# A change to a kernel

A Trainium2 kernel in Tile. Each change is traced through the code before it is run; then its result is given, and at the end why.

## The inputs

From the reference program:

~~~python
D_MODEL = 1024
BATCH = 1
SEQ = 256
DEPTH = 2
GRID_W = 64
CTX_LEN = 256
HEAD_DIM = 64
GQA_HEADS = 8
GQA_KV_HEADS = 2
GQA_GROUP = GQA_HEADS // GQA_KV_HEADS
NA_HEADS = 8
NA_KH = 8
NA_KW = 16
MLA_HEADS = 8
MLA_NOPE = 64
MLA_ROPE = 32
MLA_V = 64
MLA_KV_RANK = 256
N_BRANCH = 3
D_FF = 4 * D_MODEL
Q_BLOCK = 128
ROPE_THETA = 10000.0
EPS = 1e-6
IN_SIZES = (
    GQA_HEADS * HEAD_DIM,
    GQA_KV_HEADS * HEAD_DIM,
    GQA_KV_HEADS * HEAD_DIM,
    NA_HEADS * HEAD_DIM,
    NA_HEADS * HEAD_DIM,
    NA_HEADS * HEAD_DIM,
    MLA_HEADS * (MLA_NOPE + MLA_ROPE),
    MLA_KV_RANK,
    MLA_ROPE,
    N_BRANCH * D_MODEL,
)
W_IN_COLS = sum(IN_SIZES)
kernel_name = 'hybrid_gqa_natten_mla_dit_block'
_drawn_inputs = setup_inputs
def setup_inputs(seed: int = 0) -> dict:
    key = jax.random.key(seed)
    ks = jax.random.split(key, 24)
    d = D_MODEL
    def nrm(k, shape, scale):
        return jax.random.normal(k, shape, jnp.float32) * scale
    def gain(k, shape):
        return 1.0 + 0.01 * jax.random.normal(k, shape, jnp.float32)
    return {
        'x': nrm(ks[0], (BATCH, SEQ, d), 1.0),
        'c': nrm(ks[1], (BATCH, d), 1.0),
        'ctx': nrm(ks[2], (BATCH, CTX_LEN, d), 1.0),
        'c_ctx': nrm(ks[3], (d,), 1.0),
        'w_mod': nrm(ks[4], (DEPTH, d, 6 * d), 0.5 * d ** -0.5),
        'b_mod': nrm(ks[5], (DEPTH, 6 * d), 0.02),
        'norm1_g': gain(ks[6], (DEPTH, d)),
        'norm2_g': gain(ks[7], (DEPTH, d)),
        'w_in': nrm(ks[8], (DEPTH, d, W_IN_COLS), d ** -0.5),
        'gqa_q_norm': gain(ks[9], (DEPTH, HEAD_DIM)),
        'gqa_k_norm': gain(ks[10], (DEPTH, HEAD_DIM)),
        'na_rpb': nrm(ks[11], (DEPTH, NA_HEADS, 2 * NA_KH - 1, 2 * NA_KW - 1), 0.1),
        'mla_kv_norm': gain(ks[12], (DEPTH, MLA_KV_RANK)),
        'mla_w_uk': nrm(ks[13], (DEPTH, MLA_KV_RANK, MLA_HEADS * MLA_NOPE), MLA_KV_RANK ** -0.5),
        'mla_w_uv': nrm(ks[14], (DEPTH, MLA_KV_RANK, MLA_HEADS * MLA_V), MLA_KV_RANK ** -0.5),
        'w_o_gqa': nrm(ks[15], (DEPTH, GQA_HEADS * HEAD_DIM, d), (GQA_HEADS * HEAD_DIM) ** -0.5),
        'w_o_na': nrm(ks[16], (DEPTH, NA_HEADS * HEAD_DIM, d), (NA_HEADS * HEAD_DIM) ** -0.5),
        'w_o_mla': nrm(ks[17], (DEPTH, MLA_HEADS * MLA_V, d), (MLA_HEADS * MLA_V) ** -0.5),
        'w_out': nrm(ks[18], (DEPTH, d, d), d ** -0.5),
        'w_mlp1': nrm(ks[19], (DEPTH, d, D_FF), d ** -0.5),
        'w_mlp2': nrm(ks[20], (DEPTH, D_FF, d), D_FF ** -0.5),
        'final_norm_g': gain(ks[21], (d,)),
    }
def setup_inputs(seed=0):
    import zlib
    import numpy as np
    out = dict(_drawn_inputs(seed))
    spreads = {}
    factors = {'norm1_g': 8.0,
     'norm2_g': 8.0,
     'gqa_q_norm': 8.0,
     'gqa_k_norm': 8.0,
     'na_rpb': 8.0,
     'mla_kv_norm': 8.0,
     'mla_w_uk': 2.716,
     'final_norm_g': 5.491}
    for name, (base, spread) in spreads.items():
        noise = np.random.default_rng([zlib.crc32(name.encode()), seed]).standard_normal(out[name].shape)
        drawn = base * np.exp(spread * noise) if base else spread * noise
        out[name] = __import__('jax').numpy.asarray(drawn.astype(out[name].dtype))
    for name, factor in factors.items():
        out[name] = (out[name] * factor).astype(out[name].dtype)
    return out
~~~

## The kernel

This version passes the check below. Parts that the changes do not touch are left out, as marked.

~~~python
import heapq
from contextlib import ExitStack
import numpy as np
import concourse.bass as bass
import concourse.tile as tile
from concourse import mybir
from concourse.masks import make_identity
F32 = mybir.dt.float32
F32R = mybir.dt.float32r
AF = mybir.ActivationFunctionType
ALU = mybir.AluOpType
AX = mybir.AxisListType
PSUM = bass.MemoryType.PSUM
P = 128
D = 1024
KC = 8
NLAT = 256
# ... lines 18 to 21 left out
EPS = 1e-6
# ... lines 23 to 25 left out
SH1, SC1, G1, SH2, SC2, G2 = range(6)
# ... lines 27 to 33 left out
GQ_ORDER = [0, 4, 1, 5, 2, 6, 3, 7]
O_COND = 0
O_N1 = 16
O_N2 = O_N1 + 16
O_KV = O_N2 + 16
O_BM = O_KV + 4
O_END = O_BM + 96
RAW = 3
SPLIT = 3
SLOTS = 41
BR = {"N": NA, "L": ML, "G": GA}
SEQ = (
    "start more4 yL c2 v1 c7 c0 c3 c4 c1 raw2 k1 c6 c5 k2 q1 w rope q0 q3 less v0 k0 ckv q2 attn yN l1 k3 l0 gG7 "
    "l3 l2 a2 w crow gG1 sN gN5 gG3 w gL2 yG raw1 a1 w w w oN3 a0 gL5 raw4 w oN0 w gN4 w gL3 at raw1 gN0 gG2 w "
    "gL6 oN2 oL0 w w gG4 gN7 w less gL1 gN3 gL0 raw6 w gN1 gG5 oG1 w w sL oN1 w oL1 sG oG0 gG0 w gN6 oG2 w gN2 "
    "gL4 gL7 oL2 loadx oL3 gG6 oG3 W more5 norm w M",
    "w q0 rope v0 q1 yN q2 ckv k0 v1 k2 w w w a0 w k1 k3 drop attn w q3 w a2 gN4 yL l0 l1 gL1 w a1 w w gG5 w gG1 "
    "l2 w l3 gG6 gN3 gL6 sN oN3 oN2 oL1 gL0 gG0 more1 gG2 gN0 at yG gL3 gL2 gN7 gN1 gN5 oL0 gL7 gN2 oN0 sL raw4 "
    "oG2 oN1 gG3 oG3 gL5 gL4 gG7 oG1 oG0 gG4 oL3 gN6 sG oL2 norm W M",
)
def it(name, *args, keys=()):
    return (name, args, list(keys))
def mix(items, extra, every=1):
    out, n, extra = [], 0, list(extra)
    for i in items:
        out.append(i)
        if i[2]:
            n += 1
            if extra and n % every == 0:
                out.append(extra.pop(0))
    assert not extra, len(extra)
# ... lines 65 to 67 left out
def word(l, w, wms):
    def tm(name, i=0):
        a = () if name == "ckv" else (i,)
        return it(name, l, *a, keys=[("tm", l, name, i, h) for h in range(2)])
    n = int(w[1]) if w[1:].isdigit() else None
    if w[0] == "c" and n is not None:
        return [it("wmc", l, n, keys=[("modc", l, n, h) for h in range(2)])]
    if w == "w":
        return [wms.pop(0)]
    if w[0] in "qk" and n is not None:
# ... lines 78 to 80 left out
    if w[0] == "a" and n is not None:
        return [tm("ga", n)]
    if w[0] == "l" and n is not None:
        return [it("ml", l, n, keys=[("t", l, "mlq", n), ("ukv", l, n)])]
    if w == "ckv":
        return [tm("ckv")]
    if w == "rope":
        return [it("rope", l, keys=[("rope", l, i) for i in range(3)])]
    if w == "at":
# ... lines 90 to 96 left out
    if w == "norm":
        return [it("norm", l, SC2, SH2)]
    if w == "W":
        return [it("wout", l, c, j, keys=[("wout", l, c)] if j == 0 else []) for j in halves_of(l) for c in range(KC)]
    if w == "M":
# ... lines 102 to 104 left out
    return [it(w, *(() if w in ("start", "less", "loadx", "crow", "drop") else (l,)))]
def mlp(l, wms):
# ... lines 107 to 116 left out
    out += [it("norm", l + 1, SC1, SH1), it("more", 6)]
# ... lines 118 to 121 left out
    out.append(it("less"))
# ... lines 123 to 139 left out
def schedule():
    wms = [it("wm", l, part, kc, keys=[("mod", l, part, kc)])
           for l, part in [(0, p) for p in (G1, SC2, SH2, G2)] + [(1, p) for p in (SC1, SH1, G1, SC2, SH2, G2)]
# ... lines 143 to 151 left out
def key_size(k):
    if k[0] == "rope":
# ... lines 154 to 157 left out
def in_cols(name, i):
# ... lines 159 to 162 left out
    if name == "ckv":
# ... lines 164 to 172 left out
    if name == "rope":
# ... lines 174 to 177 left out
def host_tile(k, a):
# ... lines 179 to 181 left out
    if kind == "modc":
        _, _, c, h = k
        w = a["w_mod"][l][512 * h:512 * (h + 1)]
        w = np.concatenate([w[:, p * D + c * P:p * D + (c + 1) * P] for p in (SC1, SH1)], axis=1)
        return rows(w, 4)
    if kind == "mod":
        _, _, part, c = k
        return a["w_mod"][l][:, part * D + c * P:part * D + (c + 1) * P].T
# ... lines 190 to 224 left out
SL_W, SL_E, SL_G = 0.5, 10.0, 13.0
SL_M = 15.0
ANY = True
COLD = 9.0
# ... lines 229 to 235 left out
class Lender:
# ... lines 237 to 240 left out
    def give(self, thing):
        self.free.append(thing)
# ... lines 243 to 249 left out
WHOLE, WHOLE_F, HALF, HALF_R = "whole", "whole_f", "half", "half_r"
class Arena(Lender):
# ... lines 252 to 274 left out
    def give(self, s):
        if s.parent is None:
            self.free.append(s.home)
            return
        what = s.parent[0]
        s.parent[1] += 1
        self.halves[what].append(s)
        if s.parent[1] == 2:
            self.halves[what] = [o for o in self.halves[what] if o.parent is not s.parent]
            self.free.append(s.home)
# ... lines 285 to 287 left out
class Banks(Lender):
# ... lines 289 to 299 left out
    def give(self, b):
        self.used[b.kind] -= 1
        self.free.append(b)
class Window(Lender):
# ... lines 304 to 311 left out
    def give(self, thing):
        self.used -= 1
class Planner:
# ... lines 315 to 317 left out
        self.now, self.seq = 0.0, 0
# ... lines 319 to 323 left out
    def at(self, t, fn):
# ... lines 325 to 336 left out
    def give(self, lender, thing):
        lender.give(thing)
        self.serve(lender)
# ... lines 340 to 391 left out
        for e, cost, fn in choices:
# ... lines 393 to 407 left out
    def run(self):
        while self.events:
            self.now = self.events[0][0]
            while self.events and self.events[0][0] <= self.now + 1e-9:
# ... lines 412 to 418 left out
def v2_(n):
    return 0.07 + n * 0.00065
class Leaf:
    def __init__(self, prog, n, pairs):
        self.prog, self.n, self.pairs = prog, n, pairs
    def done(self):
        self.n -= 1
        if self.n == 0:
            for lender, thing in self.pairs:
                self.prog.pl.give(lender, thing)
# ... lines 429 to 431 left out
    def wait(self):
        for e in self.evs:
            yield ("wait", e)
class Prog:
    def __init__(self, tc, aps):
# ... lines 437 to 442 left out
        self.pl = Planner()
        self.evs = {}
    def nm(self, s):
        self.uid += 1
        return f"{s}_{self.uid}"
# ... lines 448 to 451 left out
    def set(self, *key):
        self.pl.set(self.ev(*key))
    def fork(self, gen, pri=None):
        self.spawn(gen, self.cur[0], self.cur[1] if pri is None else pri)
    def spawn(self, gen, order, pri=1):
# ... lines 457 to 465 left out
        self.pl.spawn(g(), order, pri)
    def wait(self, *key):
        yield ("wait", self.ev(*key))
    def slot(self, n):
        return (yield ("get", self.arena, n))
    def free(self, *slots):
        for s in slots:
            self.pl.give(self.arena, s)
    def bank(self, kind="mm"):
        return (yield ("get", self.banks, kind))
    def unbank(self, b):
        self.pl.give(self.banks, b)
    def act(self, n, fn, slack=0.0):
        yield ("act", a_(n), fn, slack)
    def dve(self, n, fn, slack=0.0):
        yield ("dve", v_(n), fn, slack)
    def dve2(self, n, fn, slack=0.0):
        yield ("dve", v2_(n), fn, slack)
    def needs(self, name, args):
# ... lines 485 to 492 left out
        if name == "ckv":
            return [HALF] * 2 + [WHOLE] * 2
        if name == "rope":
# ... lines 496 to 512 left out
        if name == "norm":
            return [HALF] * 4 + [WHOLE] * KC
        if name == "loadx":
# ... lines 516 to 518 left out
        if name == "crow":
# ... lines 520 to 522 left out
        if name == "attn":
# ... lines 524 to 533 left out
    def take(self, mem, kind=WHOLE):
        for i, (k, s) in enumerate(mem):
            if k == kind:
                return mem.pop(i)[1]
        raise KeyError(kind)
    def take_pair(self, mem, n):
        if n == T:
            s = self.take(mem)
            return s, s.ap[:, 0, :], s.ap[:, 1, :]
        s = self.take(mem, HALF_R)
        return s, s.ap[:, :n], s.ap[:, n:2 * n]
    def dma_thread(self):
        nc = self.nc
        for i, k in enumerate(self.keys):
            r = yield ("get", self.raw, None)
            n = key_size(k)
# ... lines 550 to 556 stand in the diff
        nc = self.nc
        yield from self.transfer(n)
        if self.keys[i][0] in ("mod", "modc"):
            self.raws[i] = r
            self.set("w", i)
            return
        pair = yield ("get", self.split, None)
        hi, lo = pair[0], pair[1]
        yield from self.act(n, lambda: nc.scalar.copy(hi[:, :n], r[0][:, :n]), SL_W)
        yield from self.dve(n, lambda: nc.vector.tensor_tensor(lo[:, :n], r[0][:, :n], hi[:, :n].bitcast(F32),
# ... lines 567 to 579 left out
    def give_raw(self, r):
        if r[1] is not None and not self.keep_more:
            self.free(r[1])
        else:
            self.pl.give(self.raw, r)
    def it_raw(self, n, mem):
        for _ in range(n):
            s = self.take(mem, WHOLE_F)
            self.pl.give(self.raw, (s.ap.rearrange("p a b -> p (a b)"), s))
    def release(self, keys):
        for k in keys:
            i = self.index[k]
            self.leaf[i] -= 1
            if self.leaf[i] == 0:
                pair = self.spl.pop(i)
                if len(pair) == 2 or self.keep_more:
                    self.pl.give(self.split, pair)
                else:
                    self.free(*pair[2])
    def it_more(self, n, mem):
        self.keep_more = True
        for _ in range(n):
            s = [self.take(mem) for _ in range(2)]
            hi, lo = (x.ap.rearrange("p a b -> p (a b)") for x in s)
            self.pl.give(self.split, (hi, lo, s))
    def it_less(self, mem):
        yield from self.wait("less", self.less_n)
# ... lines 607 to 611 left out
        for r in [r for r in self.raw.free if r[1] is not None]:
# ... lines 613 to 619 left out
    def acc(self, out, a, b):
# ... lines 621 to 636 left out
    def wcols(tl, n, w, c0=0, cw=None, off=0):
        cw = w if cw is None else cw
        return [tuple(x[:, off + k * w + c0:off + k * w + c0 + cw] for x in tl[:2]) for k in range(n)]
    def hcols(self, h, j):
        out = []
        for c in range(KC):
            r = slice(0, h.n) if j is None else slice(j * NLAT, (j + 1) * NLAT)
            evs = h.ev[c][:h.n // NLAT] if j is None else [h.ev[c][j]]
# ... lines 645 to 649 left out
    def hilo(self, hi, lo, src, n, scale=None, slack=0.0):
        nc = self.nc
        if scale is None:
            yield from self.act(n, lambda: nc.scalar.copy(hi, src), slack)
            yield from self.dve(n, lambda: nc.vector.tensor_tensor(lo, src, hi.bitcast(F32), ALU.subtract), slack)
        else:
            yield from self.act(n, lambda: nc.scalar.activation(hi, src, AF.Copy, scale=scale), slack)
            yield from self.dve(n, lambda: nc.vector.scalar_tensor_tensor(lo, src, scale, hi.bitcast(F32),
                                                                          ALU.mult, ALU.subtract), slack)
    def mod_tile(self, l, part):
        if (l, part) not in self.mod:
            self.mod[(l, part)] = self.pool_c.tile([P, KC, 2], F32, tag=f"mod{part}", bufs=2, name=self.nm("mod"))
        return self.mod[(l, part)]
    def it_wmc(self, l, c, mem):
# ... lines 664 to 667 left out
        bank = yield from self.bank("sm")
        ps = bank.ap
        for h, i in enumerate(idx):
            yield ("wait", self.ev("w", i))
            w = self.raws.pop(i)
            def fn():
                for g in range(4):
                    nc.tensor.matmul(ps[32 * g:32 * g + 32, 0:256], self.cond32[:, 4 * h + g, :],
                                     w[0][:, g * 256:(g + 1) * 256], start=h == 0, stop=h == 1,
                                     tile_position=(0, 32 * g))
            yield ("pe", 0.5, fn)
            self.give_raw(w)
        s = yield ("get", self.wmt, None)
        yield from self.act(256, lambda: nc.scalar.copy(s[:, 0:256], ps[:, 0:256]))
        def sel():
            for i in range(2):
                nc.tensor.matmul(ps[:, 256 + 2 * i:258 + 2 * i], s[:, i * P:(i + 1) * P], self.sel, start=True, stop=True)
        yield ("pe", 0.32, sel)
        self.pl.give(self.wmt, s)
        A, B = self.mod_tile(l, SC1), self.mod_tile(l, SH1)
        o = O_BM + l * 48
        def fin():
            nc.vector.tensor_scalar(A[:, c, :], ps[:, 256:258], self.bm1[:, c:c + 1],
                                    self.cc[:, O_N1 + l * 8 + c:O_N1 + l * 8 + c + 1], ALU.add, ALU.mult)
            nc.vector.tensor_scalar(B[:, c, :], ps[:, 258:260], self.cc[:, o + SH1 * 8 + c:o + SH1 * 8 + c + 1],
                                    None, ALU.add)
        yield ("dve", 0.2, fin)
        self.unbank(bank)
        self.set("modc", c)
    def it_crow(self, mem):
        nc = self.nc
        rows = [self.take(mem, WHOLE_F) for _ in range(2)]
        self.crow = [x.ap.rearrange("p a b -> p (a b)") for x in rows]
# ... lines 701 to 703 left out
        for j in range(2):
            for h in range(2):
                bank = yield from self.bank("sm")
                def fn():
                    for k in range(4):
                        nc.tensor.matmul(bank.ap[:, k * P:(k + 1) * P],
                                         self.cond[:, 4 * h + k, j:j + 1].broadcast_to([P, P]), self.ident,
                                         start=True, stop=True)
                yield ("pe", 0.443, fn)
                yield from self.act(512, lambda: nc.scalar.copy(self.crow[j][:, h * 512:(h + 1) * 512], bank.ap))
                self.unbank(bank)
        self.set("crow")
    def keep_warm(self):
        nc, pl = self.nc, self.pl
        yield ("sleep", 2.0)
        while not self.ending and pl.now < 2000:
            if pl.busy["pe"] <= pl.now - IDLE and not pl.pend["pe"] and self.banks.free:
                def fn():
                    if self.banks.free:
                        nc.tensor.matmul(self.banks.free[0].ap[:, 0:256], self.zero,
                                         self.zero[:, 0:1].broadcast_to([P, 256]), start=True, stop=True)
                yield ("pe", 0.112, fn)
            else:
                yield ("sleep", 0.1)
    def cond_ready(self):
        yield ("sleep", 4.6)
# ... lines 730 to 733 left out
    def it_wm(self, l, part, fc, mem):
# ... lines 735 to 737 left out
        yield from self.wait("crow")
        w = self.raws.pop(i)
        nj = 2 if (l + 1 < DEPTH or part in (SC1, SH1)) else 1
        if (l, part) not in self.wm_acc:
            self.wm_acc[(l, part)] = [KC, self.pool_c.tile([P, KC, 2, 2], F32, tag=f"wa{part}", name=self.nm("wa"))]
        acc = self.wm_acc[(l, part)]
        for j in range(nj):
            for h in range(2):
                r = slice(h * 512, (h + 1) * 512)
                yield ("dve", 0.73, lambda: nc.vector.tensor_tensor_reduce(
                    self.junk, w[0][:, r], self.crow[j][:, r], 1.0, 0.0, ALU.mult, ALU.add,
                    accum_out=acc[1][:, fc, j, h:h + 1]), SL_M)
# ... lines 750 to 752 left out
        acc[0] -= 1
        if acc[0]:
            return
        m = self.mod_tile(l, part)[:, :, 0:nj]
        t = acc[1][:, :, 0:nj, :]
        def fin():
            bm = self.cc[:, O_BM + (l * 6 + part) * 8:O_BM + (l * 6 + part) * 8 + 8]
            nc.vector.tensor_tensor(m, t[:, :, :, 0], t[:, :, :, 1], ALU.add)
            nc.vector.tensor_tensor(m, m, bm.unsqueeze(2).broadcast_to([P, KC, nj]), ALU.add)
            if part in (SC1, SC2):
                o = (O_N1 if part == SC1 else O_N2) + l * 8
                g = self.cc[:, o:o + 8].unsqueeze(2).broadcast_to([P, KC, nj])
                nc.vector.scalar_tensor_tensor(m, m, 1.0, g, ALU.add, ALU.mult)
            elif part == G1:
                nc.vector.tensor_scalar(m, m, 0.5, None, ALU.mult)
        yield ("dve", 0.4, fin, SL_E)
        self.set("mod", l, part)
    def stat(self, st, c, x, n, pos):
        nc = self.nc
        nb = self.nb[st[:-1]]
        acc = nb.acc[:, pos:pos + n]
        if c == 0:
            yield from self.act(n, lambda: nc.scalar.activation(acc, x, AF.Square))
            self.set("stat", st, 0)
            return
        last = c == KC - 1
        if c > 1:
            yield from self.wait("sq", st, c - 1)
        q = yield ("get", nb.sq, None)
        self.set("sq", st, c)
        yield from self.act(n, lambda: nc.scalar.activation(q[:, :n], x, AF.Square))
        yield from self.wait("stat", st, c - 1)
        if last:
            self.st_last[st] = q
        else:
# ... lines 788 to 822 stand in the diff
    def norm_buffers(self, mem, key):
        nb = self.nb[key] = self.H()
        nb.slots = [self.take(mem, HALF) for _ in range(4)]
        nb.acc = nb.slots[0].ap
        nb.sq = Lender([x.ap for x in nb.slots[1:]])
    def new_h(self, mem, n, users):
        h = self.H()
        h.n = n
        h.slots = []
# ... lines 832 to 839 left out
    def it_norm(self, l, sc, sh, mem):
        n = NLAT if (l == 1 and sc == SC2) else T
        first = sc == SC1
# ... lines 843 to 851 left out
        self.free(*self.nb.pop((l, sc)).slots)
    def norm_half(self, l, sc, sh, h, j):
        nc = self.nc
        st, nb = (l, sc, j), self.nb[(l, sc)]
        rb = yield from self.rstd_rows(st, NLAT, j * NLAT)
        yield from self.wait("mod", l, sc)
        yield from self.wait("mod", l, sh)
        A, B = self.mod_tile(l, sc), self.mod_tile(l, sh)
        left = Leaf(self, KC, [(self.banks, rb)])
        r = slice(j * NLAT, (j + 1) * NLAT)
        def chunk(c):
            s = yield ("get", nb.sq, None)
            t, x = s[:, :NLAT], self.xh[j][c]
            a, b = A[:, c, j:j + 1], B[:, c, j:j + 1]
            hi, lo = h.hi(c)[:, r], h.lo(c)[:, r]
            yield from self.dve(NLAT, lambda: nc.vector.scalar_tensor_tensor(t, x, a, rb.ap[:, :NLAT], ALU.mult, ALU.mult),
                                0.7 * c)
            left.done()
            yield from self.act(NLAT + 100, lambda: nc.scalar.activation(hi, t, AF.Identity, bias=b))
            yield from self.dve(NLAT, lambda: nc.vector.scalar_tensor_tensor(lo, t, b, hi.bitcast(F32),
                                                                             ALU.add, ALU.subtract))
            self.pl.give(nb.sq, s)
            self.pl.set(h.ev[c][j])
        for c in range(KC):
            self.fork(chunk(c), 0)
        if sc == SC1 and j == 1:
# ... lines 878 to 880 left out
    def it_start(self, mem):
# ... lines 882 to 884 left out
        self.hs[(0, SC1)] = h
        self.set("h", 0, SC1)
# ... lines 887 to 892 left out
        st = (0, SC1, 0)
        self.norm_buffers(mem, (0, SC1))
        def sq(c):
            yield from self.wait("x", 0, c)
            yield from self.stat(st, c, self.x[c], T, 0)
        xslots = self.xslots
        for c in range(KC):
            self.fork(sq(c), 0)
        rb = yield from self.rstd_rows(st, T, 0)
        left = Leaf(self, KC, [(self.banks, rb)])
        def chunk(c):
            x, hi, lo = self.x[c], h.hi(c), h.lo(c)
            yield from self.dve(T, lambda: nc.vector.tensor_tensor(x, x, rb.ap, ALU.mult), 0.7 * c)
            left.done()
            yield from self.wait("modc", c)
            A, B = self.mod_tile(0, SC1), self.mod_tile(0, SH1)
# ... lines 909 to 916 stand in the diff
        for c in range(KC):
            self.fork(chunk(c), 0)
        for c in range(KC):
            yield ("wait", h.ev[c][1])
        self.free(*own, *xslots, *self.nb.pop((0, SC1)).slots)
    def load_x(self, mem, i):
        nc = self.nc
        self.xslots, self.x = [], []
        for c in range(KC):
# ... lines 926 to 935 left out
    def it_loadx(self, mem):
        self.load_x(mem, 1)
        yield ("sleep", 0.0)
    def project(self, keys, n, after):
        l = keys[0][1]
        yield from self.wait("h", l, SC1)
        h = self.hs[(l, SC1)]
# ... lines 943 to 945 left out
        bank = yield from self.bank()
        yield from self.acc(bank.ap[:, :n], self.wcols(w[0], KC, P), ms)
# ... lines 948 to 950 left out
    def stack_q(self, key, n, scale, bank, mem):
# ... lines 952 to 955 left out
        def hi():
            for s in range(2):
                if scale is None:
                    nc.scalar.copy(a[s][ROWS[s]], bank.ap[ROWS[s], :n])
                else:
                    nc.scalar.activation(a[s][ROWS[s]], bank.ap[ROWS[s], :n], AF.Copy, scale=scale)
        def lo():
            for s in range(2):
                h = a[s][ROWS[s]].bitcast(F32)
                if scale is None:
                    nc.vector.tensor_tensor(a[s][ROWS[1 - s]], bank.ap[ROWS[s], :n], h, ALU.subtract)
                else:
                    nc.vector.scalar_tensor_tensor(a[s][ROWS[1 - s]], bank.ap[ROWS[s], :n], scale, h,
                                                   ALU.mult, ALU.subtract)
        yield ("act", 2 * a_(n), hi, SL_E)
        yield ("dve", 2 * v_(n), lo, SL_E)
        self.unbank(bank)
        self.qk[key], self.stacked[key] = [slot], a
        self.set(*key)
    def stack_k(self, key, bank, mem):
# ... lines 976 to 991 left out
        self.unbank(bank)
        yield ("any", (("dve", 2 * v2_(T), lambda: twice(False)), ("act", 2 * a_(T), lambda: twice(True))), SL_E)
# ... lines 994 to 999 left out
    def it_nak(self, l, p, mem):
        yield from self.project([("t", l, "nak", p)], T, lambda bank: self.stack_k(("nak", l, p), bank, mem))
        if (l, p) == (0, 2):
            self.set("less", 0)
    def tok_major(self, keys, toks, after):
        l = keys[0][1]
        yield from self.wait("h", l, SC1)
        h = self.hs[(l, SC1)]
        w = yield from self.weights(keys)
        ws = self.wcols(w[0], 4, 256) + self.wcols(w[1], 4, 256)
        for i in range(0, len(toks), 2):
# ... lines 1011 to 1013 left out
            for j in range(2):
                yield from self.acc(bank.ap[:, j * 256:(j + 1) * 256], ms[j], ws)
# ... lines 1016 to 1018 left out
    def v_evac(self, key, t0, bank, ps, mem):
        s = self.take(mem)
        v = s.ap.rearrange("p a b -> p (a b)").rearrange("p (t q x d) -> p (t q) x d", t=2, q=2, x=4)
        src = ps.rearrange("p t (q j d) -> p (t q) j d", q=2, j=2)
        yield from self.hilo(v[:, :, 0:4:3, :], v[:, :, 1:3, :], src, 512, None, SL_E)
        self.unbank(bank)
        self.vals[key + (t0,)] = s
        self.set(*key, t0)
    def it_nav(self, l, i, mem):
        yield from self.tok_major([("tm", l, "nav", i, h) for h in range(2)], range(4),
                                  lambda t0, bank, ps: self.v_evac(("v", l, NA, i), t0, bank, ps, mem))
    def it_ckv(self, l, mem):
        nc = self.nc
        ss = self.pool_c.tile([P, 4], F32, tag="ss4", bufs=1, name=self.nm("ss4"))
        banks = []
        def after(t0, bank, ps):
            s = self.take(mem, HALF)
            r = s.ap
            for j in range(2):
                yield from self.act(256, lambda: nc.scalar.activation(r[:, j * 256:(j + 1) * 256], ps[:, j, :],
                                                                      AF.Square, accum_out=ss[:, t0 + j:t0 + j + 1]))
            banks.append((t0, bank, ps, r, s))
            if len(banks) == 2:
                self.fork(self.ckv_norm(l, ss, banks, mem), 0)
        yield from self.tok_major([("tm", l, "ckv", 0, h) for h in range(2)], range(4), after)
    def ckv_norm(self, l, ss, banks, mem):
        nc = self.nc
        yield ("act", 1.5, lambda: nc.scalar.activation(ss, ss, AF.Sqrt, bias=self.eps, scale=1.0 / 256))
        yield ("dve", 0.1, lambda: nc.vector.reciprocal(ss, ss))
        rows = {}
        for t0, bank, ps, r, s in banks:
            for j in range(2):
                t = t0 + j
                rows[t] = r[:, j * 256:(j + 1) * 256]
                yield from self.dve(256, lambda: nc.vector.tensor_scalar(rows[t], ps[:, j, :], ss[:, t:t + 1], None,
                                                                         ALU.mult))
            self.unbank(bank)
        self.ckv = []
# ... lines 1057 to 1070 left out
    def it_rope(self, l, mem):
        nc = self.nc
        yield from self.wait("h", l, SC1)
# ... lines 1074 to 1141 left out
    def it_ml(self, l, p, mem):
# ... lines 1143 to 1147 left out
        bank = yield from self.bank()
# ... lines 1149 to 1156 left out
        yield from self.wait("ckv", l)
        bank = yield from self.bank()
# ... lines 1159 to 1232 left out
    def ga_prep(self, l):
# ... lines 1234 to 1240 left out
        for i, (ty, t, x, nh, s) in enumerate(rows):
            sq = (t1, t2)[i % 2][:, :nh * 64]
# ... lines 1243 to 1385 left out
    def job(self, l, g, qt, qleaf):
# ... lines 1387 to 1389 left out
        bank = yield from self.bank("sc")
# ... lines 1391 to 1401 left out
        sm = self.pool_c.tile([P, 6], F32, tag="sm", bufs=8, name=self.nm("sm"))
# ... lines 1403 to 1406 left out
        elif br == NA:
            h = 2 * g["p"] + s
            yield from self.wait("bias", l, h)
# ... lines 1410 to 1434 left out
        def scale(act):
# ... lines 1436 to 1452 left out
        bank = yield from self.bank("pt")
        ps = bank.ap
# ... lines 1455 to 1477 left out
    def pv(self, l, g):
# ... lines 1479 to 1482 left out
        bank = yield from self.bank("pv")
        ps = bank.ap[:, 0:NLAT]
# ... lines 1485 to 1487 left out
        for k0 in range(0, nk, 2):
            def fn():
                for k in (k0, k0 + 1):
                    mm(ps, v[o + k], hi[:, k, :], start=k == 0, stop=False)
                    mm(ps, v[o + k], lo[:, k, :], start=False, stop=k == nk - 1)
# ... lines 1493 to 1528 left out
    def it_gate(self, l, b, f, mem):
        nc = self.nc
        n = T if l == 0 else NLAT
        def after(bank):
            s = self.take(mem, HALF)
            yield from self.act(n, lambda: nc.scalar.activation(s.ap[:, :n], bank.ap[:, :n], AF.Tanh,
                                                                scale=0.5), SL_E)
# ... lines 1536 to 1588 left out
        bank = yield from self.bank()
# ... lines 1590 to 1602 left out
    def resid(self, l, c, js, bank, g, st, dst=None):
# ... lines 1604 to 1639 left out
    def mlp_act(self, l, q, j, bank, n, mem):
        nc = self.nc
        rs = self.take(mem, HALF)
# ... lines 1643 to 1647 left out
        yield from self.dve(n, lambda: nc.vector.tensor_tensor(r, r, r, ALU.mult), SL_E)
        yield from self.dve(n, lambda: nc.vector.tensor_tensor(lo, r, hi.bitcast(F32), ALU.subtract), SL_E)
        self.free(rs)
        self.u[(l, q, j)] = (hi, lo, s)
        self.set("u", l, q, j)
    def it_mlp2(self, l, q, c, half, mem):
        n = T if (l == 0 and half is None) else NLAT
        keys = [("mlp2", l, q, c)]
        uses = 1 if half is None else len(halves_of(l))
        w = yield from self.weights(keys, uses)
        r = slice(0, n) if half is None else slice(half * NLAT, (half + 1) * NLAT)
# ... lines 1659 to 1662 left out
        bank = yield from self.bank()
        ms = [lambda j=j: hidden(j) for j in range(8)]
        yield from self.acc(bank.ap[:, :n], self.wcols(w[0], KC, P), ms)
        self.release(keys)
        k = self.u_left.setdefault((l, q), KC * (1 if half is None else len(halves_of(l))))
        self.u_left[(l, q)] = k - 1
        if k == 1:
            self.free(*[self.u.pop((l, q, j))[2] for j in range(8)])
        if half == 1 and c == KC - 1:
            self.set("less", self.less_n)
        yield from self.wait("mod", l, G2)
        if half is not None:
# ... lines 1675 to 1681 left out
            self.fork(self.resid(l, c, [half], bank, self.mod_tile(l, G2),
                                 (l + 1, SC1), dst))
        else:
            self.fork(self.resid(l, c, list(range(n // NLAT)), bank, self.mod_tile(l, G2), None))
    def it_xtok(self, l, mem):
        nc = self.nc
        self.xt = [[self.take(mem, HALF).ap for _ in range(2)] for _ in range(2)]
        yield from self.wait("stat", (l, SC2, 0), KC - 1)
        for t in range(2):
            for hf in range(2):
                bank = yield from self.bank("sm")
                def tr():
                    for c in range(4):
                        nc.tensor.transpose(bank.ap[:, c * P:(c + 1) * P],
                                            self.xh[0][4 * hf + c][:, t * P:(t + 1) * P], self.ident)
# ... lines 1697 to 1700 left out
                self.unbank(bank)
                self.set("xt", t, hf)
    def it_final(self, l, mem):
# ... lines 1704 to 1706 left out
        self.fss = self.pool_c.tile([P, 2, 4], F32, tag="fss", name="fss")
# ... lines 1708 to 1711 left out
        for hf in range(2):
            bank = yield from self.bank("sm")
            def fn():
                for k in range(4):
                    nc.tensor.matmul(bank.ap[:, k * P:(k + 1) * P], m[:, 4 * hf + k, 0:1].broadcast_to([P, P]),
                                     self.ident, start=True, stop=True)
            yield ("pe", 0.95, fn)
            o = self.g2row[hf]
            yield from self.act(512, lambda: nc.scalar.copy(o, bank.ap), SL_E)
            self.unbank(bank)
            self.set("g2row", hf)
    def it_mlp2k(self, l, ks, mem):
# ... lines 1724 to 1727 left out
        if ks[0] == 0:
            self.accs = []
            for _ in range(4):
                self.accs.append((yield from self.bank("acc")))
        last = ks[-1] == 31
        if last:
            self.ending = True
            yield ("act", 1.4, lambda: nc.scalar.activation(self.warm, self.eps, AF.Sqrt))
        for t in range(2):
            for hf in range(2):
# ... lines 1738 to 1743 left out
                if last:
                    self.fork(self.last_sum(l, t, hf, out), 0)
        self.release(keys)
        for k in ks:
            self.free(self.u.pop((l, k // 8, k % 8))[2])
    def last_sum(self, l, t, hf, bank):
# ... lines 1750 to 1753 left out
        yield from self.dve(512, lambda: nc.vector.tensor_tensor(tmp, bank.ap, self.g2row[hf], ALU.mult))
        self.unbank(bank)
        yield from self.wait("xt", t, hf)
        yield from self.dve(512, lambda: nc.vector.tensor_tensor(x, x, tmp, ALU.add))
        yield ("act", 0.66, lambda: nc.scalar.activation(tmp, x, AF.Square, accum_out=ss[:, hf:hf + 1]))
        self.pl.give(self.ftmp, tmp)
        if hf == 0:
            yield ("dve", 0.1, lambda: nc.vector.tensor_scalar(ss[:, 2:3], ss[:, 0:1], 1.0 / D, EPS, ALU.mult, ALU.add))
            self.set("fss", t)
        else:
            yield from self.wait("fss", t)
            yield ("act", 0.2, lambda: nc.scalar.activation(ss[:, 3:4], ss[:, 1:2], AF.Sqrt, bias=ss[:, 2:3],
                                                            scale=1.0 / D))
            yield ("dve", 0.1, lambda: nc.vector.reciprocal(ss[:, 3:4], ss[:, 3:4]))
            self.set("frs", t)
        yield from self.dve(512, lambda: nc.vector.tensor_tensor(x, x, self.fgain[hf], ALU.mult), 0.5)
        yield from self.wait("frs", t)
        if hf:
            yield ("dve", 0.4, lambda: nc.vector.tensor_scalar(x, x, ss[:, 3:4], None, ALU.mult))
        else:
            yield from self.act(512, lambda: nc.scalar.activation(x, x, AF.Copy, scale=ss[:, 3:4]))
        eng = nc.sync if hf else nc.scalar
        eng.dma_start(self.a["out"][t * P:(t + 1) * P, hf * 512:(hf + 1) * 512], x)
    def consts(self):
        nc, c = self.nc, self.pool_c
        self.cc = c.tile([P, O_END], F32, tag="cc", name="cc")
        nc.scalar.dma_start(self.cc, self.a["cols"])
        tb = self.tb = c.tile([P, 384], F32, tag="tb", name="tb")
        self.tab_c = tb[:, 0:128].rearrange("p (t d) -> p t d", t=2)
        self.tab_s = tb[:, 128:256].rearrange("p (t d) -> p t d", t=2)
        self.ml_c = tb[:, 256:320].rearrange("p (t d) -> p t d", t=2)
# ... lines 1785 to 1792 stand in the diff
        self.zero = c.tile([P, P], mybir.dt.bfloat16, tag="zero", name="zero")
        nc.gpsimd.memset(self.zero, 0.0)
        self.sel = c.tile([P, 2], F32, tag="sel", name="sel")
        nc.vector.tensor_reduce(self.sel, self.ident.rearrange("p (g j) -> p j g", g=4)[:, 0:2, :], AX.X, ALU.add)
        self.bm1 = c.tile([P, KC], F32, tag="bm1", name="bm1")
        nc.vector.tensor_scalar(self.bm1, self.cc[:, O_BM + SC1 * 8:O_BM + SC1 * 8 + 8], 1.0, None, ALU.add)
        self.cond = c.tile([P, KC, 2], F32, tag="cond", name="cond")
        cv = self.cc[:, O_COND:O_COND + 16]
        e = c.tile([P, 16], F32, tag="sig", name="sig")
        nc.scalar.activation(e, cv, AF.Exp, scale=-1.0)
        nc.vector.tensor_scalar(e, e, 1.0, None, ALU.add)
        nc.vector.reciprocal(e, e)
        nc.vector.tensor_tensor(self.cond, cv.rearrange("p (k j) -> p k j", j=2),
                                e.rearrange("p (k j) -> p k j", j=2), ALU.mult)
    def ga_tables(self, l):
        nc, c = self.nc, self.pool_c
        self.ga_c = c.tile([P, 2, 2, 64], F32, tag="gac", name=self.nm("gac"))
        self.ga_s = c.tile([P, 2, 2, 64], F32, tag="gas", name=self.nm("gas"))
        self.ga_g = c.tile([P, 128], F32, tag="gag", name=self.nm("gag")).rearrange("p (y d) -> p y d", y=2)
        yield from self.wait("tabs")
        yield ("hw", 0.45, lambda: nc.scalar.dma_start(self.ga_g.rearrange("p y d -> p (y d)"), self.a["gains"][:, l * 128:(l + 1) * 128]))
        yield ("sleep", 2.0)
        yield ("dve", 1.5, lambda: self.ga_table_ops(l), SL_G)
    def ga_table_ops(self, l):
        nc = self.nc
        for ty, s in ((0, S_A), (1, 1.0)):
            g = self.ga_g[:, ty, :]
            if s != 1.0:
                nc.vector.tensor_scalar(g, g, s, None, ALU.mult)
            for t in range(2):
                nc.vector.tensor_tensor(self.ga_c[:, ty, t, :], self.tab_c[:, t, :], g, ALU.mult)
                nc.vector.tensor_tensor(self.ga_s[:, ty, t, 0:32], self.tab_s[:, t, 0:32], g[:, 32:64], ALU.mult)
                nc.vector.tensor_tensor(self.ga_s[:, ty, t, 32:64], self.tab_s[:, t, 32:64], g[:, 0:32], ALU.mult)
# ... lines 1826 to 1831 left out
    def dense(self):
        for n, (name, args, keys) in enumerate(self.items):
# ... lines 1834 to 1837 left out
            if gen is None:
                continue
            if name in ("start", "attn", "ysplit", "norm", "loadx", "less", "final", "xtok", "gatr", "crow", "drop"):
                self.spawn(gen, n, 0 if name in ("start", "norm", "final", "gatr") else 1)
                continue
            yield ("get", self.window, None)
            def body(gen=gen):
                yield from gen
                self.pl.give(self.window, None)
            self.spawn(body(), n, 0 if name == "wmc" else 1)
    def build(self, es):
        tc, nc = self.tc, self.nc
        es.enter_context(tc.manual_schedule())
        self.pool_c = es.enter_context(tc.tile_pool(name="const", bufs=1))
        pool = es.enter_context(tc.tile_pool(name="main", bufs=1))
        psum = es.enter_context(tc.tile_pool(name="psum", bufs=1, space=PSUM))
# ... lines 1854 to 1856 left out
        self.arena = Arena(lambda i, dt: pool.tile([P, 2, T], dt, tag=f"s{i}", name=self.nm("s")), SLOTS)
# ... lines 1858 to 1860 left out
        self.mod, self.wm_acc, self.st_last = {}, {}, {}
        self.qk, self.stacked, self.vals, self.bias, self.bias_n = {}, {}, {}, {}, {}
        self.ysp, self.ysp_leaf, self.gt, self.m, self.msp, self.msp_slots = {}, {}, {}, {}, {}, {}
        self.nb, self.y, self.yleaf = {}, {}, {}
# ... lines 1865 to 1868 left out
        self.pl.busy["hw"] = 0.55
        self.pl.at(0.55, lambda: None)
# ... lines 1871 to 1875 left out
        self.pl.run()
_INS = ["xT", "cols", "tabs", "gains", "fgain", "bias", "wts"]
def host_arrays(a):
# ... lines 1879 to 1889 left out
    gains = np.broadcast_to(gains[None, :], (P, 256))
    fgain = np.broadcast_to(a["final_norm_g"][None, :], (P, D))
# ... lines 1892 to 1919 left out
    return {"xT": xT, "cols": cols, "tabs": tabs, "gains": gains, "fgain": fgain, "bias": b, "wts": wts}
def kernel(**inputs):
# ... lines 1922 to 1930 left out
    aps["out"] = nc.dram_tensor("out_0_dram", (NLAT, D), F32, kind="ExternalOutput").ap()
# ... lines 1932 to 1936 left out
~~~

## The check

Each version is built for the chip and then run in the instruction-level simulator with its race detector on. The run must end, and the outputs must be finite and agree with the reference within bounds. A version can fail by a data race, a semaphore race, a deadlock, NaN or inf, wrong values, a read of memory that it has not written, or a refusal by the build. The simulator fills memory that was never written with NaN and refuses most reads of bytes that still belong to an earlier tile. Tile gives a tile its slot at its first write; tiles of one tag take their slots in the order in which the code first writes them, while other ready work may be reordered; a deadlock over slots is found when the kernel is built. The race detector takes semaphore waits and drains, with what follows from them, as order. Queue order serves between TensorE's matmuls and transposes, except in the row-tile case below; on another engine it does not order a compute instruction's write after an earlier compute instruction's read, whatever the distance. It also counts as data races, when nothing orders them, two engines on one PSUM bank and 32-partition quadrant, reads included; two matmuls from different row tiles of one tiling mode into one bank and quadrant; and two Pool instructions in which different Q7 cores both read or both write the same 16 partitions, the cores being counted from each operand's start partition. A wait on an engine's compute instruction covers its earlier compute instructions. Most reads of SBUF or PSUM bytes last written under another tensor's name are refused, padding included.

## Change 1, to the kernel above

~~~diff
--- before.py
+++ after.py
@@ -550,7 +550,7 @@
             yield ("hw", 0.475, lambda: nc.sync.dma_start(r[0][:, :n], self.a["wts"][i, :, :n]), 1.5)
             self.spawn(self.arrive(i, r, n), i)
     def transfer(self, n):
-        yield ("sleep", 0.65)
+        yield ("sleep", 1.2)
         yield ("dma", n * (1.25e-3 if n > 512 else 1.45e-3), lambda: None)
         yield ("sleep", 1.2)
     def arrive(self, i, r, n):
@@ -788,35 +788,18 @@
             yield from self.dve(n, lambda: nc.vector.tensor_tensor(acc, acc, q[:, :n], ALU.add))
             self.pl.give(nb.sq, q)
         self.set("stat", st, c)
-    def rstd(self, st, n, pos):
-        nc = self.nc
-        yield from self.wait("stat", st, KC - 3)
-        yield ("act", 1.4, lambda: nc.scalar.activation(self.warm, self.eps, AF.Sqrt))
+    def rstd_rows(self, st, n, pos):
+        nc = self.nc
         yield from self.wait("stat", st, KC - 1)
         bank = yield from self.bank("sm")
-        ps = bank.ap
+        ps = bank.ap[:, :n]
         q, nb = self.st_last.pop(st), self.nb[st[:-1]]
         def fn():
-            for t in range(n // P):
-                nc.tensor.matmul(ps[:, t:t + 1], nb.acc[:, pos + t * P:pos + (t + 1) * P], self.ones[:, 0:1],
-                                 start=True, stop=False)
-                nc.tensor.matmul(ps[:, t:t + 1], q[:, t * P:(t + 1) * P], self.ones[:, 0:1], start=False, stop=True)
-        yield ("pe", 0.4 * (n // P), fn)
+            nc.tensor.matmul(ps, self.mean.broadcast_to([P, P]), nb.acc[:, pos:pos + n], start=True, stop=False)
+            nc.tensor.matmul(ps, self.mean.broadcast_to([P, P]), q[:, :n], start=False, stop=True)
+        yield ("pe", 2 * 4 * n / 2400.0, fn)
         self.pl.give(nb.sq, q)
-        rs = self.pool_c.tile([P, 4], F32, tag="rs", bufs=2, name=self.nm("rs"))[:, :n // P]
-        yield ("act", 0.2, lambda: nc.scalar.activation(rs, ps[:, :n // P], AF.Sqrt, bias=self.eps, scale=1.0 / D))
-        yield ("dve", 0.1, lambda: nc.vector.reciprocal(rs, rs))
-        self.unbank(bank)
-        return rs
-    def rstd_rows(self, st, n, pos):
-        nc = self.nc
-        rs = yield from self.rstd(st, n, pos)
-        bank = yield from self.bank("sm")
-        def fn():
-            for t in range(n // P):
-                nc.tensor.matmul(bank.ap[:, t * P:(t + 1) * P], rs[:, t:t + 1].broadcast_to([P, P]), self.ident,
-                                 start=True, stop=True)
-        yield ("pe", 0.11 * (n // P), fn)
+        yield from self.dve(n, lambda: nc.vector.tensor_scalar(ps, ps, EPS, -0.5, ALU.add, ALU.mult))
         return bank
     class H:
         pass
@@ -909,8 +892,8 @@
             def affine():
                 for j in range(2):
                     r = slice(j * NLAT, (j + 1) * NLAT)
-                    nc.vector.tensor_scalar(x[:, r], x[:, r], A[:, c, j:j + 1], B[:, c, j:j + 1], ALU.mult, ALU.add)
-            yield ("dve", 2 * v2_(NLAT), affine)
+                    nc.scalar.activation(x[:, r], x[:, r], AF.Identity, bias=B[:, c, j:j + 1], scale=A[:, c, j:j + 1])
+            yield ("act", 0.85, affine)
             yield from self.hilo(hi, lo, x, T)
             for j in range(2):
                 self.pl.set(h.ev[c][j])
@@ -1785,8 +1768,8 @@
         self.ml_s = tb[:, 320:384].rearrange("p (t d) -> p t d", t=2)
         self.ident = c.tile([P, P], F32, tag="ident", name="ident")
         make_identity(nc, self.ident)
-        self.ones = c.tile([P, 1], F32, tag="ones", name="ones")
-        nc.gpsimd.memset(self.ones, 1.0)
+        self.mean = c.tile([P, 1], F32, tag="mean", name="mean")
+        nc.gpsimd.memset(self.mean, 1.0 / D)
         self.eps = c.tile([P, 1], F32, tag="eps", name="eps")
         nc.gpsimd.memset(self.eps, EPS)
         self.warm = c.tile([P, 1], F32, tag="warm", name="warm")
~~~

### Trace

1. The diff, hunk by hunk.
 - `transfer`: the first sleep goes from 0.65 to 1.2. No buffer is named.
 - `rstd` is removed and merged into `rstd_rows`. One "sm" bank instead of two; the `rs` tag is gone; two matmuls use `self.mean`; a VectorE `tensor_scalar` works in place on PSUM.
 - `affine` in `it_start` moves from VectorE to ScalarE, with `scale=A[:, c, j:j + 1]` and `bias=B[:, c, j:j + 1]`.
 - `consts`: the tile `ones` (1.0) becomes `mean` (1.0 / D), same [P, 1] size.

2. Hunk 1: can a longer sleep break order? `yield ("sleep", 1.2)` only moves the planner's clock, so the order in which instructions are emitted may shift. The load itself, `nc.sync.dma_start(r[0][:, :n], ...)`, is unchanged, and Tile generates the semaphores from tile accesses. `arrive` still begins with `yield from self.transfer(n)`. This affects the plan only. A slot deadlock from a different order cannot be excluded by arithmetic on the printed lines, but no resource count changed here.

3. Hunk 2, operands of the matmuls. `self.mean.broadcast_to([P, P])` is a stationary [128, 128] fp32 operand with step 0; `nb.acc[:, pos:pos + n]` is the moving operand. At the start stage n = T = 512 and pos = 0: output `ps = bank.ap[:, :512]`, 2048 bytes, exactly one bank. In `norm_half`, n = 256 and pos = 0 or 256: output 1024 bytes. The first matmul has `start=True, stop=False` and the second `start=False, stop=True`, over the same columns and partitions, so the second one adds. That matches the PSUM accumulation rule in the Trainium skill.

4. Are the inputs written? `nb.acc` gets chunk 0's square from `stat` with c = 0, then chunks 1 to 6 through the `tensor_tensor` add. At c = 7 (`last`) the square stays in q, kept as `self.st_last[st] = q`, and `set("stat", st, 7)` follows. `rstd_rows` waits on `("stat", st, KC - 1)`, which is 7. So acc + q is the sum of all eight squares, and the contraction over 128 partitions times 1/1024 gives the mean square, ms, on every output partition. The value in `ps` is the right one up to here.

5. Who writes `mean`? `nc.gpsimd.memset(self.mean, 1.0 / D)` in `consts`, under that name. 1/1024 is exact in fp32. The printed lines hold no other use of `self.ones` or of `self.rstd`; uses in left-out lines cannot be judged.

6. The removed blocks. `yield from self.wait("stat", st, KC - 3)` was only there to place the warm-up Sqrt; the event is still set. The `rs` tile had its only printed use there. `self.warm` and `self.eps` are still allocated, and `it_mlp2k` and `ckv_norm` still use them. The bank formerly released inside `rstd` no longer exists; the remaining one is returned and released through `Leaf(self, KC, [(self.banks, rb)])` after eight `done()` calls. Bank pressure falls.

7. What does the new evacuation compute? The line is `nc.vector.tensor_scalar(ps, ps, EPS, -0.5, ALU.add, ALU.mult)`. The form is (in op0 s1) op1 s2, as `nc.vector.tensor_scalar(ss[:, 2:3], ss[:, 0:1], 1.0 / D, EPS, ALU.mult, ALU.add)` elsewhere shows. So the bank holds (ms + 1e-6) * -0.5. The removed code gave 1/sqrt(ms + eps). Is there a later root or reciprocal? The next line is `return bank`, and the consumers multiply directly: `nc.vector.tensor_tensor(x, x, rb.ap, ALU.mult)` and the `scalar_tensor_tensor(t, x, a, rb.ap[:, :NLAT], ALU.mult, ALU.mult)`. Nothing repairs it. Normalisation becomes multiplication by -ms/2, so a row of rms r leaves with rms about r^3/2. This is wrong on every schedule.

8. Finite or overflowing? Run magnitudes.
 - Start: x rms 1, so ms is about 1 and the factor is -0.5. `norm1_g` is near 8, so h has rms about 4.
 - Attention branches: weights of unit gain, v near 4, the MLA value near 8 through `mla_kv_norm`. With half gates and G1 of std about 0.3, x becomes rms roughly 2.
 - Norm 2, layer 0: ms about 4, factor -2, gain 8: h about 35.
 - MLP: `mlp_act` multiplies r by itself, so hidden values reach about 1.5e3; `w_mlp2` has 4096 rows at scale 1/32, gain 2; times G2 about 0.3 gives x near 900.
 - Norm 1, layer 1: ms about 8e5, factor 4e5, h about 900 * 4e5 * 8 = 3e9.
 - Attention passes v linearly: x about 1e9.
 - Norm 2, layer 1: ms about 1e18, h about 1e9 * 5e17 * 8 = 4e27.
 - `nc.vector.tensor_tensor(r, r, r, ALU.mult)`: 1e55, beyond the fp32 limit of 3.4e38. Result inf.

9. How sensitive is that? Take x only at rms 1.2 after layer 0's attention: h is 7, x after the MLP about 36, layer 1's h about 2e5, x about 6e4, norm 2's h near 1e15, its square near 1e30. Then in `last_sum` the `AF.Square` of x near 1e30 overflows. With inf in the hidden layer, the lo part, `tensor_tensor(lo, r, hi.bitcast(F32), ALU.subtract)`, becomes inf - inf = NaN, and the matmul spreads it along the token's row. So the wrong factor compounds cubically and then overflows, under either estimate.

10. Hardware rules for the same line: VectorE reads and writes PSUM in fp32, one PSUM tensor input, immediates as scalars. That is legal. In `norm_half`, x is in SBUF and rb in PSUM, so only one PSUM input. The PE write, the VectorE rewrite and the VectorE reads share a bank, with Tile's dependency tracking between them.

11. Hunk 3. `nc.scalar.activation(x[:, r], x[:, r], AF.Identity, bias=B..., scale=A...)` computes A*x + B, the same as mult then add; both are [P, 1] pointer operands, which ScalarE accepts. `A` and `B` are written by `fin` in `it_wmc`, before `yield from self.wait("modc", c)` ends. The loop's j = 0 and j = 1 cover columns 0–255 and 256–511, which are disjoint. `hilo` then reads x on ScalarE and VectorE, with Tile's semaphores. Sound.

12. Weighing. The hunks other than the merged norm hold up on the printed lines; an unseen use of `ones` is a small risk. The certain fault is `ALU.mult` where the inverse root is needed. It makes values wrong from the first norm, and by layer 1's MLP or the final squares fp32 overflows, so a non-finite value is the expected sign. Finite wrong values are the second possibility. The forecast is a failure by inf or NaN.

Verdict before the run: it produces NaN or inf (chance of passing: 2 in 100).

### Result

The version produced NaN or inf.

~~~text
NonfiniteError: dt.float32@s_326_7762_set:[[1024, 128], [1, 256]]_acted has 16223 nonfinite elements, 49.5086669921875%
~~~

## Trying a fix

Step 7 found it: `ALU.mult` with -0.5 is no inverse root. The message's 16223 nonfinite values are 49.5% of its 128 x 256 view, likely layer 1's overflow. The repair supplies the root and reciprocal on the one merged bank, using instruction forms printed in `ckv_norm`.

~~~diff
--- before.py
+++ after.py
@@ -800,5 +800,6 @@
         yield ("pe", 2 * 4 * n / 2400.0, fn)
         self.pl.give(nb.sq, q)
-        yield from self.dve(n, lambda: nc.vector.tensor_scalar(ps, ps, EPS, -0.5, ALU.add, ALU.mult))
+        yield from self.act(n, lambda: nc.scalar.activation(ps, ps, AF.Sqrt, bias=self.eps))
+        yield from self.dve(n, lambda: nc.vector.reciprocal(ps, ps))
         return bank
     class H:
~~~

The bank already holds the mean square on every partition, so `AF.Sqrt` with bias `self.eps` and then `reciprocal` give the removed factor, broadcast as the consumers need it. Both work in place in fp32, ordered through the same tile. One more planned ScalarE step shifts the emission order, which could expose a slot deadlock. A value fault hidden behind the overflow, or a left-out use of `self.ones` or `self.rstd`, is less likely, since the build finished. Chance of passing: 88 in 100.

The patched version passed the check.

The patched version passed, which confirms that the missing inverse root was the fault; it was not run on a chip. The patch cures it and keeps the single bank and the `self.mean` matmuls. It gives up the evacuation by one VectorE instruction, since a ScalarE `AF.Sqrt` stands in the chain again. The longer sleep and the ScalarE `affine` passed together with it. "likely layer 1's overflow" rests in part on left-out lines.

## Why change 1 failed

The rule is the program's own arithmetic: the consumers multiply by the returned bank, so the bank must hold 1/sqrt(ms + EPS). Before the change, `AF.Sqrt` with `scale=1.0 / D` and `nc.vector.reciprocal(rs, rs)` saw to that. A chip would compute the same wrong factor (not run).

The trace in hindsight. The deciding step was 7, which read the two ALU ops in order and found no later root or reciprocal; steps 8 and 9 carried the growth through. One slip, in two steps. Step 8 puts `w_mlp2` at scale 1/32 with gain 2, but the inputs give `D_FF ** -0.5`, which is 1/64, so 4096 rows have gain 1 and x is near 450. Step 9's 36 carries the same factor of 2 and should be about 18. The halved x is cubed by each of the two norms that follow, so step 8's layer 1 norm 2 gives about 8e24 in place of 4e27, whose square still overflows.

The result settles the doubt between inf and finite wrong values. A tile filled to about half fits a rectified hidden layer in step 8's layer 1 MLP better than step 9's last sum. Step 8 placed the overflow at the VectorE `r, r, r` product; the word "acted" likely points to a ScalarE write before it, in left-out lines. Steps 2 and 5 rested partly on left-out lines, and the pass of the patched version bears them out for that version.

To carry over. When a normalisation is folded into one two-op instruction, evaluate both ops on a sample value and check that the inverse root is still computed; if it is not, carry the magnitude through every later norm and square to tell finite error from overflow.
